# A change to a kernel

A Trainium2 kernel in raw Bass. Each change is traced through the code before it is run; then its result is given, and at the end why.

## The inputs

From the reference program:

~~~python
D_MODEL = 1024
BATCH = 1
SEQ = 256
DEPTH = 2
MLA_HEADS = 4
QK_NOPE_DIM = 128
QK_ROPE_DIM = 64
QK_HEAD_DIM = QK_NOPE_DIM + QK_ROPE_DIM
V_HEAD_DIM = 128
Q_LORA_RANK = 256
KV_LORA_RANK = 128
ROPE_THETA = 10000.0
SB_HEADS = 4
SB_HEAD_DIM = 128
D_FF = 2816
CONV_WIDTH = 3
BLOCK_Q = 128
SUB = 16
N_SUB = BLOCK_Q // SUB
EPS = 1e-6
N_MOD = 6
MLA_WIDTH = MLA_HEADS * V_HEAD_DIM
SB_WIDTH = SB_HEADS * SB_HEAD_DIM
IN_SPLITS = (Q_LORA_RANK, KV_LORA_RANK, QK_ROPE_DIM, SB_WIDTH, SB_WIDTH, SB_WIDTH, D_MODEL, D_MODEL)
D_IN = sum(IN_SPLITS)
IN_SPLIT_POINTS = [sum(IN_SPLITS[:i + 1]) for i in range(len(IN_SPLITS) - 1)]
GRID_W = 64
CTX_LEN = 256
HEAD_DIM = 64
N_HEADS_A = 8
N_KV_A = 2
N_HEADS_B = 8
N_KV_B = 2
BRANCH_WIDTH = 512
CONV_K = 3
WINDOW = 128
Q_BLOCK = 128
N_BRANCH = 3
N_EXPERTS = 16
EXPERT_HIDDEN = 1024
CAPACITY_FACTOR = 2
ROPE_BASE = 10000.0
NEG_INF = -1e30
KV_A = N_KV_A * HEAD_DIM
KV_B = N_KV_B * HEAD_DIM
KV_END = 2 * KV_A + 2 * KV_B
def setup_inputs(seed=0):
    out = dict(first_inputs(seed))
    for name, value in second_inputs(seed + 1).items():
        if name != "x":
            out[name + "_2"] = value
    return out
def setup_inputs(seed=0):
    import zlib
    import numpy as np
    out = dict(_drawn_inputs(seed))
    spreads = {}
    factors = {'g_norm1': 7.918,
     'b_in': 6.365,
     'g_q_lat': 8.0,
     'g_kv_lat': 8.0,
     'g_q_head': 8.0,
     'g_k_head': 8.0,
     'g_norm2': 5.15,
     'b_conv': 5.183,
     'ctx_2': 2.939,
     'g_mix_2': 5.053,
     'g_ffn_2': 17.013,
     'qg_a_2': 38.721,
     'kg_a_2': 37.868,
     'qg_b_2': 50.464,
     'kg_b_2': 58.255,
     'sink_b_2': 8.0}
    for name, (base, spread) in spreads.items():
        noise = np.random.default_rng([zlib.crc32(name.encode()), seed]).standard_normal(out[name].shape)
        drawn = base * np.exp(spread * noise) if base else spread * noise
        out[name] = __import__('jax').numpy.asarray(drawn.astype(out[name].dtype))
    for name, factor in factors.items():
        out[name] = (out[name] * factor).astype(out[name].dtype)
    return out
~~~

## The kernel

This version passes the check below. Parts that the changes do not touch are left out, as marked.

~~~python
from contextlib import ExitStack
import numpy as np
import concourse.bass as bass
from concourse import mybir
F32 = mybir.dt.float32
I32 = mybir.dt.int32
U32 = mybir.dt.uint32
ALU = mybir.AluOpType
ACT = mybir.ActivationFunctionType
AX = mybir.AxisListType.X
P = 128
T = 256
D = 1024
KT = D // P
SLOTS = 6
CH = 4096
EPS = 1e-6
FF = 2816
FT = FF // P
H1 = 4
SC_MLA = 192 ** -0.5
SC_SB = 128 ** -0.5
HB = 8
SC_B = 64 ** -0.5
E = 16
CAP = 32
GROUP = 4
GROUPS = E // GROUP
BIG = -1e30
TRIPS = {"a0": 1, "b1": 2, "d0": 1, "e0": GROUPS, "d1": 1, "e1": GROUPS}
PHASES = ["a0", "b1", "d0", "e0", "d1", "e1"]
def each(name, n):
    return [(name, i) for i in range(n)]
def shares(phase, site, t=0):
    def part(name, i, js, streams):
        return [(name, 4 * i + j, s) for j in js for s in streams]
# ... lines 37 to 54 left out
def plan_up():
    return each("up", FT) + each("down", KT)
def plan_heads(n, scores, turn, value, early=(), before=(), after=()):
    out = list(scores(0)) + list(scores(1)) + list(early)
    for h in range(n):
        out += list(before if h == n - 1 else ()) + turn(h) + list(after if h == n - 1 else ())
        if h + 2 < n:
            out += scores(h + 2)
        out += value(h)
    return out
def mla_heads():
    return plan_heads(H1, lambda h: [("s", 2 * h), ("s", 2 * h + 1)], lambda h: [("turn", h)],
                      lambda h: [("mla_v", h)], early=[("gates", 0)], before=[("gates", 1)])
NORMED = each("kk", 2) + each("qa", 4) + each("qb", 4)
def pairs(layer):
    return [(s, p) for s in range(2 if layer == 0 else 1) for p in range(HB // 2)]
# ... lines 71 to 98 left out
def unit(layer, i):
    s, p = pairs(layer)[i // 4]
    return s, 2 * p + i % 2, i % 4 // 2
def branch_jobs(b, phase):
    return [x for t in range(KT) for x in ([("gate" + b, t)] if b == "c" or t >= 2 else []) + [("br" + b, t)]]
# ... lines 104 to 113 left out
    elif phase in ("d0", "d1"):
# ... lines 115 to 137 left out
        def branch_chunks(b):
            at = 4 * "abc".index(b)
            mine = [("own", 4 + i) if i < 8 else ("next", i - 8) for i in range(at, at + 4) if i < 8 or phase == "d0"]
            return [("gate" + b, 0)] + mine[0:1] + [("w" + b, 0)] + mine[1:2] + [("gate" + b, 1)] + mine[2:4]
# ... lines 142 to 147 left out
CHUNK_PLANS = {ph: plan_chunks(ph) for ph in PHASES}
CHUNKS = {ph: len(CHUNK_PLANS[ph]) for ph in PHASES}
assert all(CHUNKS[ph] % SLOTS == 0 for ph in PHASES if TRIPS[ph] > 1), CHUNKS
PLANS = {ph: plan(ph) for ph in PHASES}
NUMBER = {ph: {x: j for j, x in enumerate(PLANS[ph])} for ph in PHASES}
CONST = {}
ROUND = 12582912.0
TWO_PI = (6.28125, 0.0019350051879882812, 3.019916e-07)
PER = {
    "b1": {
        "sq_ready": 4, "root_ready": 5, "h_ready": 16, "act_step": 12, "log_ready": 1, "sb_ready": 4,
        "probs_ready": 8, "conv_ready": 22, "gate_ready": 22, "h_scaled": 16, "dve_step": 78, "product_done": 16,
# ... lines 160 to 169 left out
def constants():
    parts = []
    def put(name, a):
        CONST[name] = (sum(x.shape[1] for x in parts), a.shape[1])
        parts.append(a.astype(np.float32))
    i = np.arange(P)
# ... lines 176 to 189 left out
    put("freq", np.tile(freq, 4)[:, None])
    put("sign", np.tile(np.repeat([-1.0, 1.0], 32), 2)[:, None])
# ... lines 192 to 197 left out
    put("cos", np.tile(c.T, (4, 1)))
# ... lines 199 to 201 left out
NC_COLS = sum(w for _, w in CONST.values())
NC_FIRST = CONST["window"][0]
NC_BOTH = CONST["colhalf"][0]
NC_SECOND = NC_BOTH + NC_COLS - NC_FIRST
NC_ROOM = NC_FIRST + 1536
def layout(fields):
    at, out = 0, {}
    for name, w in fields:
        out[name] = (at, w)
        at += w
    return out, at
# ... lines 213 to 216 left out
class Book:
    def __init__(self, nc, ctx, per):
        self.nc, self.ctx, self.per = nc, ctx, per
        self.signals, self.engine, self.loop, self.seen, self.totals = [], None, None, {}, {}
    def semaphore(self, name):
        s = Signal(self, name)
        self.signals.append(s)
        return s
    def start(self, engine):
        if self.engine:
            self.totals[self.engine] = {s.name: (s.base + s.taken, s.all) for s in self.signals}
        self.engine, self.loop = engine, None
        for s in self.signals:
            s.base = s.taken = s.made = s.all = 0
    def enter(self, name, reg):
        self.loop = (name, reg)
        for s in self.signals:
            s.base, s.taken, s.made = s.base + s.taken, 0, 0
    def leave(self, name, trips):
        for s in self.signals:
            n = self.per.get((name, s.name), 0)
            assert not self.per or s.taken in (0, n), (self.engine, name, s.name, s.taken, n)
            if s.made:
                self.seen[name, s.name] = s.made
            s.base, s.taken, s.made = s.base + trips * n, 0, 0
        self.loop = None
class Signal:
    def __init__(self, book, name):
        self.book, self.name = book, name
        self.sem = book.ctx.enter_context(book.nc.semaphore(name))
        self.base = self.taken = self.made = self.all = 0
    def inc(self):
        self.made += 1
        self.all += 1 if not self.book.loop else TRIPS[self.book.loop[0]]
        return self.sem, 1
    def take(self, n=1):
        self.taken += n
        if self.book.loop:
            name, reg = self.book.loop
            return self.sem, reg * self.book.per.get((name, self.name), 1) + (self.base + self.taken)
        return self.sem, self.base + self.taken
    def skip(self, n=1):
        self.taken += n
class Rings:
    def __init__(self, nc, ctx):
        self.banks = [ctx.enter_context(nc.psum_tensor(f"bank{b}", [P, 512], F32)) for b in range(8)]
        self.full_sem = [ctx.enter_context(nc.semaphore(f"bank{b}_full")) for b in range(8)]
        self.free_sem = [ctx.enter_context(nc.semaphore(f"bank{b}_free")) for b in range(8)]
        self.slot_full = [ctx.enter_context(nc.semaphore(f"slot{s}_full")) for s in range(SLOTS)]
        self.slot_used = [ctx.enter_context(nc.semaphore(f"slot{s}_used")) for s in range(SLOTS)]
    def phase(self, name, reg=0):
        self.name, self.reg = name, reg
        self.job0 = self.chunk0 = 0
        for ph in PHASES[:PHASES.index(name)]:
            self.job0 += TRIPS[ph] * len(PLANS[ph]) // 8
            self.chunk0 += TRIPS[ph] * CHUNKS[ph]
    def use(self, job, i):
        j = NUMBER[self.name][job, i]
        return j % 8, self.reg * (len(PLANS[self.name]) // 8) + (self.job0 + j // 8 + 1)
    def bank(self, job, i=0):
        return self.banks[NUMBER[self.name][job, i] % 8]
    def full(self, job, i=0):
        b, n = self.use(job, i)
        return self.full_sem[b], n
    def free(self, job, i=0):
        b, n = self.use(job, i)
        return self.free_sem[b], n
    def filled(self, job, i=0):
        return self.full_sem[NUMBER[self.name][job, i] % 8], 1
    def freed(self, job, i=0):
        return self.free_sem[NUMBER[self.name][job, i] % 8], 1
    def chunk(self, name, i=0):
        return self.chunk0 + CHUNK_PLANS[self.name].index((name, i))
    def loaded(self, c):
        return self.slot_full[c % SLOTS], self.reg * (16 * (CHUNKS[self.name] // SLOTS)) + 16 * (c // SLOTS + 1)
    def evac(self, job, i=0):
        b, n = self.use(job, i)
        return self.free_sem[b], n + 1
def two_stacks(nc, weights, const, par1, par2, c_rows, x_cols, positions, out, per):
    ctx = ExitStack()
    with ctx:
        def sb(name, shape, dt=F32):
            return ctx.enter_context(nc.sbuf_tensor(name, shape, dt))
        book = Book(nc, ctx, per)
        R = Rings(nc, ctx)
        ring = sb("ring", [P, SLOTS, CH])
        cst = sb("cst", [P, NC_ROOM])
        pars1 = sb("pars1", [P, 2, N1])
        pars2 = sb("pars2", [P, 2, N2])
        p1 = sb("p1", [P, N1])
        crow = sb("crow", [P, 3, D])
# ... lines 308 to 311 left out
        X = sb("X", [P, KT, 2 * T])
        h = sb("h", [P, KT, 2 * T])
        WORK = 15360
        work = sb("work", [P, WORK])
        def const_of(name, j=0, w=None):
            at, width = CONST[name]
            if at >= NC_FIRST:
                at += NC_BOTH - NC_FIRST
            w = w or width
            return cst[:, at + j * w:at + (j + 1) * w]
        ident, ones, block64 = const_of("ident", 0, P), const_of("ones"), const_of("block64")
        swap32, swap64, tri = const_of("swap32"), const_of("ident")[:, 64:192], const_of("tri")
        colhalf = [const_of("colhalf")[:, 64 * j:64 * j + P] for j in range(2)]
        def slots_of(a, s):
            return a.rearrange("p (e r) -> p e r", r=64)[:, :, 32 * s:32 * s + 32]
        def q1(name, j=0, w=1):
            at, _ = PAR1[name]
            return p1[:, at + j:at + j + w]
        def q2(layer, name, j=0, w=1):
            at, _ = PAR2[name]
            return pars2[:, layer, at + j:at + j + w]
        def area(at, *shape):
            n = int(np.prod(shape))
            assert at + n <= WORK, (at, shape)
            a = work[:, at:at + n]
            if len(shape) == 2:
                a = a.rearrange("p (a b) -> p a b", a=shape[0])
            if len(shape) == 3:
                a = a.rearrange("p (a b c) -> p a b c", a=shape[0], b=shape[1])
            return a
        qf, kf = area(0, 6, T), area(1536, 6, T)
# ... lines 343 to 347 left out
        vmla = area(14080, 2, 512)
        krw, lat = h[:, 0, T:2 * T], h[:, 1:4, T:2 * T]
        latsq = h[:, 4:7, T:2 * T]
        vsb = X[:, 0:4, T:2 * T]
# ... lines 352 to 358 left out
        spent = area(14080, D)
        room = cst[:, NC_FIRST:NC_FIRST + 1536]
        trig = room[:, 0:512].rearrange("p (a b) -> p a b", a=2)
        kf2, kg2 = area(0, 2, 512), area(1024, 2, 512)
# ... lines 363 to 370 left out
        xs2c, uc, tc = area(11264, 2, 512), area(12288, 2, 512), area(13312, 2, 512)
        tmp2 = area(14336, 2, 512)
        sig2 = cst[:, NC_SECOND:NC_SECOND + 1024].rearrange("p (a b) -> p a b", a=2)
        rtmp = cst[:, NC_SECOND + 1024:NC_SECOND + 1024 + T]
        assert NC_SECOND + 1024 + T <= NC_ROOM
        spent2 = crow[:, 0]
        raw2 = [kf2[:, 0], kf2[:, 1]] + [f[:, j] for f in (qf2, qb2) for j in range(4)]
        topm, sums, sinks, parts, nsink = (small[:, 8 * j:8 * j + 8] for j in range(5))
        htok = area(0, 4, D)
        wk, vals, seli = area(4096, T), area(4352, 64), area(4416, 64)
        aff = area(4480, 2, 32)
        lg = area(4544, 4, 16)
        eidx = sb("eidx", [P, CAP], U32)
        idxc, gatec = area(4608, 2, GROUPS), area(4616, 2, GROUPS)
        og = area(4632, 2, T)
        pk = area(5144, 4, (GROUPS + 1) * P)
        xs = area(7704, KT, 2 * P)
        sge, ae = area(9752, 2, 512), area(10776, 2, 512)
        hte = area(11800, 2, 512)
        ye = area(12824, 2, D)
        eachrow = area(12824, 32, CAP)
        names = ("sq_ready", "root_ready", "h_scaled", "h_ready", "act_step", "dve_step", "log_ready",
                 "softplus_ready", "lat_ready", "q_scaled", "k_scaled", "sb_ready", "q_ready", "k_ready", "top_ready",
                 "probs_ready", "probs_normed", "merged_ready", "conv_ready", "gate_ready", "hid_ready", "c_ready", "product_done",
                 "angle_ready", "rows_ready", "picked_ready", "egate_ready", "logits_ready", "affinities_ready",
                 "slots_ready", "parts_ready", "values_ready", "first_gate")
        (sq_ready, root_ready, h_scaled, h_ready, act_step, dve_step, log_ready, softplus_ready,
         lat_ready, q_scaled, k_scaled, sb_ready, q_ready, k_ready, top_ready, probs_ready, probs_normed,
         merged_ready, conv_ready, gate_ready, hid_ready, c_ready, product_done, angle_ready, rows_ready, picked_ready,
         egate_ready, logits_ready, affinities_ready, slots_ready, parts_ready, values_ready, first_gate) = [book.semaphore(n) for n in names]
        c_in, const_in, par_in, x_in, second_in, pos_in, out_done = [ctx.enter_context(nc.semaphore(n)) for n in (
            "c_in", "const_in", "par_in", "x_in", "second_in", "pos_in", "out_done")]
        vrow = room[0:1, 512:1536].rearrange("p (a b) -> p a b", a=2)
        posi = area(1280, T).bitcast(I32)
        csig = area(2048, 6, 512)
        craw = area(5120, 3 * D)[0:1]
        ang = area(0, 5, T)
        block = ctx.enter_context(nc.Block())
        @block.sync
        def _(sp_):
            book.start("SP")
            sp_.dma_start(craw, c_rows).then_inc(c_in, 16)
            sp_.dma_start(cst[:, 0:NC_FIRST], const[:, 0:NC_FIRST]).then_inc(const_in, 16)
            for s in range(SLOTS):
                sp_.dma_start(ring[:, s, :], weights[s]).then_inc(R.slot_full[s], 16)
                if s == 1:
                    sp_.dma_start(X[:, :, 0:T], x_cols[:, 0]).then_inc(x_in, 16)
                    sp_.dma_start(pars1[:, :, :], par1[:, :, 0:N1]).then_inc(par_in, 16)
                    sp_.dma_start(vrow[:, :, :], par1[0:1, :, N1:N1 + 512]).then_inc(par_in, 16)
            rounds = weights.shape[0] // SLOTS
            with sp_.Fori(1, rounds) as i:
                for s in range(SLOTS):
                    sp_.wait_ge(R.slot_used[s], i)
                    sp_.dma_start(ring[:, s, :], weights[bass.ds(i * SLOTS + s, 1)].rearrange("a p c -> (a p) c"))\
                       .then_inc(R.slot_full[s], 16)
            R.phase("e1", GROUPS - 1)
            sp_.wait_ge(*R.evac("scat", KT - 1))
            sp_.dma_start(out, X[:, :, 0:T]).then_inc(out_done, 16)
            sp_.wait_ge(out_done, 16)
        @block.gpsimd
        def _(pool):
            pool.dma_start(posi[:, :], positions.partition_broadcast(P)).then_inc(pos_in, 16)
            R.phase("b1", 0)
            pool.wait_ge(*R.evac("lat", 3))
            pool.dma_start(pars2[:, :, :], par2).then_inc(second_in, 16)
            R.phase("b1", 1)
            pool.wait_ge(*R.evac("br", KT - 1))
            pool.dma_start(X[:, :, T:2 * T], x_cols[:, 1]).then_inc(second_in, 16)
            pool.dma_start(cst[:, NC_BOTH:NC_SECOND], const[:, NC_FIRST:NC_COLS]).then_inc(second_in, 16)
        @block.tensor
        def _(pe):
            book.start("PE")
            used = []
            def mm(o, l, r, start, stop, signal=None, turn=False):
                ins = nc.tensor.matmul(o, l, r, start=start, stop=stop, is_transpose=True) if turn else \
                    nc.tensor.matmul(o, l, r, start=start, stop=stop)
                if signal is not None:
                    ins.then_inc(*signal)
                elif used:
                    ins.then_inc(R.slot_used[used.pop(0) % SLOTS], 1)
            def product(job, i, groups):
                pe.wait_ge(*R.free(job, i))
                last = len(groups) - 1
                for g, (cols, terms) in enumerate(groups):
                    for n, (l, r) in enumerate(terms):
                        end = n == len(terms) - 1
                        mm(cols, l, r, n == 0, end, R.filled(job, i) if end and g == last else None)
            def turned(job, i, pieces):
                pe.wait_ge(*R.free(job, i))
                for n, (cols, src) in enumerate(pieces):
                    k = src.shape[0]
                    mm(cols, src, ident[0:k, 0:k], True, True,
                       R.filled(job, i) if n == len(pieces) - 1 else None, turn=True)
            def tile_of(c, k, j, w=512):
                return ring[:, c % SLOTS, k * w + j * P:k * w + (j + 1) * P]
            def sumsq(job, nt):
                pe.wait_ge(*R.free(job))
                bank = R.bank(job)
                for k in range(KT):
                    if k % 4 == 0:
                        pe.wait_ge(*sq_ready.take())
                    mm(bank[:, 0:nt], ones, h[:, k, 0:nt], k == 0, k == KT - 1, R.filled(job) if k == KT - 1 else None)
            def from_h(job, i, c, j, nt, streams=0):
                pe.wait_ge(*R.free(job, i))
                bank = R.bank(job, i)
                for k in range(KT):
                    if streams:
                        pe.wait_ge(*h_ready.take(streams))
                    mm(bank[:, 0:nt], tile_of(c, k, j), h[:, k, 0:nt], k == 0, k == KT - 1,
                       R.filled(job, i) if k == KT - 1 else None)
            def first_stack(L):
                sumsq("ss1", T)
                pe.wait_ge(*R.loaded(R.chunk("lat")))
                for j in range(4):
                    from_h("lat", j, R.chunk("lat"), j, T, 1 if j == 0 else 0)
                used.append(R.chunk("lat"))
                low, vs = R.chunk("low"), R.chunk("vsb")
                for job in ("qsb", "ksb"):
# ... lines 489 to 493 left out
                    if job == "qsb":
                        bank = R.bank("sslat")
                        pe.wait_ge(*R.evac("lat", 3))
                        product("sslat", 0, [(bank[:, 0:T], [(ones, latsq[:, 0]), (ones, latsq[:, 1])]),
                                             (bank[:, T:512], [(ones, latsq[:, 2])])])
# ... lines 499 to 504 left out
                pe.wait_ge(*lat_ready.take())
                base = ring[:, low % SLOTS, :]
                for j in range(6):
                    product("q", j, [(R.bank("q", j)[:, 0:T], [(base[:, k * 768 + j * P:k * 768 + (j + 1) * P],
                                                                lat[:, k]) for k in range(2)])])
                for j in range(4):
                    product("k", j, [(R.bank("k", j)[:, 0:T], [(base[:, 1536 + j * P:1536 + (j + 1) * P], lat[:, 2])])])
                for i in range(2):
                    product("vmla", i, [(R.bank("vmla", i)[:, :], [(lat[:, 2, i * P:(i + 1) * P],
                                                                    base[:, 2048:2560])])])
                used.append(low)
                def head_squares(job, s0, rope):
                    for m in range(2):
                        bank = R.bank(job, m)
                        product(job, m, [(bank[:, j * T:(j + 1) * T], [(ones, sq[:, s0 + 2 * m + j]), (const_of("rowhalf", j, P), sq[:, rope[m]])])
                                         for j in range(2)])
                    bank = R.bank(job, 2)
                    product(job, 2, [(bank[:, m * T:(m + 1) * T], [(colhalf[0], sq[:, s0 + 2 * m]),
                                                                   (colhalf[1], sq[:, s0 + 2 * m + 1]),
                                                                   (block64, sq[:, rope[m]])]) for m in range(2)])
# ... lines 525 to 529 left out
                for i in range(2):
                    terms = [(h[:, k, i * P:(i + 1) * P], ring[:, vs % SLOTS, k * 512:(k + 1) * 512]) for k in range(KT)]
                    terms.append((ones[0:1, :], vrow[:, bass.ds(L, 1), :].rearrange("p a n -> p (a n)")))
                    product("vsb", i, [(R.bank("vsb", i)[:, :], terms)])
                used.append(vs)
# ... lines 535 to 553 left out
                def both_gates(t):
                    cm, cs = R.chunk("gm", t // 4), R.chunk("gs", t // 4)
                    if t % 4 == 0:
                        pe.wait_ge(*R.loaded(cm))
                        pe.wait_ge(*R.loaded(cs))
                    bank = R.bank("gates", t)
                    product("gates", t, [(bank[:, n * T:(n + 1) * T], [(tile_of(c, k, t % 4), h[:, k, 0:T]) for k in range(KT)])
                                         for n, c in enumerate((cm, cs))])
                    if t % 4 == 3:
                        used.extend((cm, cs))
# ... lines 564 to 589 left out
                for t in range(KT):
                    if t >= 2:
                        both_gates(t)
                    if t == 0:
                        pe.wait_ge(*R.loaded(wm))
                        pe.wait_ge(*R.loaded(ws))
                        pe.wait_ge(*R.evac("mla_v", H1 - 1))
                    bank = R.bank("br", t)
                    product("br", t, [(bank[:, n * T:(n + 1) * T], [(tile_of(c, k, t, 1024), y[:, k]) for k in range(4)])
                                      for n, (c, y) in enumerate(((wm, ymla), (ws, ysb)))])
                used.extend((wm, ws))
# ... lines 601 to 631 left out
            def flush():
                for i in range(8):
                    if ("pad", i) in NUMBER[R.name]:
                        pe.wait_ge(*R.free("pad", i))
                        while used:
                            mm(R.bank("pad", i)[:, 0:1], ones, ones[:, 0:1], True, True)
                        pe.sem_inc(*R.filled("pad", i))
                        pe.sem_inc(*R.freed("pad", i))
                assert not used
# ... lines 641 to 653 left out
            def dense(layer):
                nt = 2 * T if layer == 0 else T
                sumsq("ss1", 2 * T)
                for job, i in dense_jobs(layer):
# ... lines 658 to 664 left out
                    elif job == "vv":
                        bank = R.bank("vv", i)
                        groups = []
                        for j in range(2):
                            tok = 2 * i + j
                            rhs = [ring[:, kv % SLOTS, k * 512:(k + 1) * 512].rearrange("p (a c n) -> p a c n", a=2, c=2)[:, :, 1]
                                   for k in range(KT)]
                            groups.append((bank[:, j * 256:(j + 1) * 256].rearrange("p (a n) -> p a n", a=2),
# ... lines 673 to 770 left out
            def gate(b, t, nt):
                c = R.chunk("gate" + b, t // 4)
                if t % 4 == 0:
                    pe.wait_ge(*R.loaded(c))
                from_h("gate" + b, t, c, t % 4, nt)
                if t % 4 == 3:
                    used.append(c)
            def branch(b, t, nt):
                w = R.chunk("w" + b)
                if t == 0:
                    pe.wait_ge(*R.loaded(w))
                    pe.wait_ge(*(R.evac("cb", 3) if b == "c" else R.evac("val" + b, nt // T * HB // 2 - 1)))
                product("br" + b, t, [(R.bank("br" + b, t)[:, 0:nt], [(tile_of(w, k, t, 1024), y2[b][:, k, 0:nt]) for k in range(4)])])
                if t == KT - 1:
                    used.append(w)
            def gather(d, nt, first):
                slots = R.bank("xs", d)[:, 0:2 * P].rearrange("p (e r) -> p e r", r=64)
                product("xs", d, [(slots[:, :, 32 * s:32 * s + 32], [
                    (htok[:, 2 * s + i, d * P:(d + 1) * P], pk[:, 2 * s + i, bass.ds(first, P)].rearrange("p (e r) -> p e r", r=32))
                    for i in range(2)]) for s in range(nt // T)])
# ... lines 791 to 808 left out
                def hidden(e):
                    pe.wait_ge(*R.evac("eu", e))
                    turned("eh", e, [(R.bank("eh", e)[:, j * P:(j + 1) * P], ae[:, e % 2, j * P:(j + 1) * P]) for j in range(4)])
# ... lines 812 to 844 left out
            for b in range(8):
                pe.sem_inc(R.free_sem[b], 1)
            pe.wait_ge(const_in, 16)
            pe.wait_ge(c_in, 16)
            R.phase("a0")
            for j in range(6):
                product("row", j, [(R.bank("row", j)[:, :], [(ones[0:1, :], craw[:, 512 * j:512 * j + 512])])])
            flush()
            with pe.Fori(0, 2) as L:
                book.enter("b1", L)
                R.phase("b1", L)
                first_stack(L)
                book.leave("b1", 2)
            for layer in range(2):
                R.phase(f"d{layer}")
                dense(layer)
                with pe.Fori(0, GROUPS) as g:
                    book.enter(f"e{layer}", g)
                    R.phase(f"e{layer}", g)
# ... lines 864 to 866 left out
        def _(act):
            book.start("ACT")
            A = nc.scalar.activation
            def logs_and_exps():
                nc.scalar.preload_act_table_set("natural_log_exp_and_others")
            def exps():
                nc.scalar.preload_act_table_set("exp_and_others")
            def sigmoids():
                nc.scalar.preload_act_table_set("sigmoid_and_others")
            def settle(ins):
                ins.then_inc(*act_step.inc())
                act.wait_ge(*act_step.take())
            def squares(nt):
                for half in range(2):
                    A(h[:, 4 * half:4 * half + 4, 0:nt], X[:, 4 * half:4 * half + 4, 0:nt], ACT.Square)\
                        .then_inc(*sq_ready.inc())
            def root(m, r, t):
                settle(A(r, m, ACT.Ln))
                settle(A(r, r, ACT.Exp, scale=-0.5))
                A(t, r, ACT.Square).then_inc(*root_ready.inc())
            def shifts(tile0, nt):
                for k in range(KT):
                    for s in range(nt // T):
                        act.wait_ge(*h_scaled.take())
                        A(h[:, k, s * T:(s + 1) * T], h[:, k, s * T:(s + 1) * T], ACT.Identity,
                          bias=mod[:, tile0 + k, s:s + 1]).then_inc(*h_ready.inc())
            def first_stack():
# ... lines 894 to 897 left out
                for j in range(4):
                    act.wait_ge(*R.full("lat", j))
                    bank = R.bank("lat", j)[:, 0:T]
                    A(lat[:, j] if j < 3 else krw, bank, ACT.Identity, bias=q1("b_lat", j))
                    A(latsq[:, j] if j < 3 else sq[:, 10], bank, ACT.Square, bias=q1("b_lat", j)).then_inc(*R.freed("lat", j))
                for job, to in (("qsb", qsb), ("ksb", ksb)):
                    for j in range(4):
# ... lines 905 to 928 left out
                def both_gates(t):
                    act.wait_ge(*R.full("gates", t))
                    if t >= 2:
                        act.wait_ge(*R.evac("br", t - 2))
                    bank, func = R.bank("gates", t), ACT.Sigmoid if t else ACT.Identity
                    A(sig1[:, t % 2, 0:T], bank[:, 0:T], func, bias=q1("b_gm", t))
                    A(sig1[:, t % 2, T:512], bank[:, T:512], func, bias=q1("b_gs", t)).then_inc(*R.freed("gates", t))
# ... lines 936 to 1054 left out
            def gate(b, t, nt):
                act.wait_ge(*R.full("gate" + b, t))
                if t >= 2:
                    act.wait_ge(*R.evac("br" + b, t - 2))
                elif b == "b":
                    act.wait_ge(*R.evac("bra", KT - 2 + t))
                A(sig2[:, t % 2, 0:nt], R.bank("gate" + b, t)[:, 0:nt], ACT.Tanh, scale=0.5).then_inc(*R.freed("gate" + b, t))
            def experts(layer):
                def gated(e):
                    act.wait_ge(*R.full("eg", e))
                    A(sge[:, e % 2], R.bank("eg", e)[:, :], ACT.Sigmoid).then_inc(*egate_ready.inc())
                def hidden(e):
                    act.wait_ge(*R.full("eh", e))
                    A(hte[:, e % 2], R.bank("eh", e)[:, :], ACT.Copy).then_inc(*R.freed("eh", e))
                def answers(e):
                    act.wait_ge(*R.full("ey", e))
                    for n in range(2):
                        for s in range(1 if layer else 2):
                            ins = A(ye[32 * e:32 * e + 32, s, 512 * n:512 * n + 512],
                                    R.bank("ey", e)[64 * n + 32 * s:64 * n + 32 * s + 32, :], ACT.Copy)
                    ins.then_inc(*R.freed("ey", e))
                gated(0)
                for e in range(1, GROUP):
                    hidden(e - 1)
                    gated(e)
                    answers(e - 1)
                hidden(GROUP - 1)
                answers(GROUP - 1)
            R.phase("a0")
            for j in range(6):
                act.wait_ge(*R.full("row", j))
                A(csig[:, j], R.bank("row", j)[:, :], ACT.Sigmoid).then_inc(*c_ready.inc())
            for n in range(2):
                act.wait_ge(*angle_ready.take())
                A(trig[:, n], ang[:, 1 + n], ACT.Sin).then_inc(*root_ready.inc())
            act.wait_ge(x_in, 16)
            act.wait_ge(par_in, 32)
            logs_and_exps()
            with act.Fori(0, 2) as L:
                book.enter("b1", L)
                R.phase("b1", L)
                first_stack()
                book.leave("b1", 2)
            act.wait_ge(second_in, 48)
            for layer in range(2):
                R.phase(f"d{layer}")
                dense(layer)
                with act.Fori(0, GROUPS) as g:
                    book.enter(f"e{layer}", g)
                    R.phase(f"e{layer}", g)
                    experts(layer)
                    book.leave(f"e{layer}", GROUPS)
                R.phase(f"e{layer}", GROUPS - 1)
                logs_and_exps()
                act.wait_ge(*R.evac("scat", KT - 1))
        @block.vector
        def _(dve):
            book.start("DVE")
            TS, TT, STT = nc.vector.tensor_scalar, nc.vector.tensor_tensor, nc.vector.scalar_tensor_tensor
            def settle(ins):
                ins.then_inc(*dve_step.inc())
                dve.wait_ge(*dve_step.take())
            def wide(a, n=2):
                return a.unsqueeze(1).to_broadcast([P, n, a.shape[1]])
            def modulate(jobs, junk, L=None):
                for n, (name, t, s) in enumerate(jobs):
                    c = R.chunk(name, t // 4)
                    if n == 0 or jobs[n - 1][1] // 4 != t // 4:
                        dve.wait_ge(*R.loaded(c))
                    if R.name in ("a0", "b1"):
                        row = crow[:, 0] if L is None or name == "own" else \
                            crow[:, bass.ds(L * (1 + s), 1)].rearrange("p a d -> p (a d)")
                    else:
                        row = crow[:, 1 + s]
                    to = mod_next if name == "next" else mod
                    tile = ring[:, c % SLOTS, (t % 4) * D:(t % 4 + 1) * D]
                    first = n + 1 < len(jobs) and jobs[n + 1][1] == t
                    ins = STT(junk[:, :] if first else tile, tile, 1.0, row, ALU.mult, ALU.mult, accum_out=to[:, t, s:s + 1])
# ... lines 1133 to 1136 left out
                    if (n == len(jobs) - 1 or jobs[n + 1][1] // 4 != t // 4) and t % 4 == 3:
                        ins.then_inc(R.slot_used[c % SLOTS], 1)
            def biased(b_ada, t0, n):
                settle(TT(mod[:, t0:t0 + n], mod[:, t0:t0 + n], b_ada[:, t0:t0 + n].unsqueeze(2).to_broadcast([P, n, 2]), ALU.add))
            def modulation(b_ada, g):
                settle(TT(mod[:, 0:16], mod_next[:, 0:16], b_ada[:, 0:16].unsqueeze(2).to_broadcast([P, 16, 2]), ALU.add))
                gain(g, 8)
            def gain(g, tile0):
                settle(STT(gains[:, :, :], mod[:, tile0:tile0 + 8], 1.0, g.unsqueeze(2).to_broadcast([P, KT, 2]), ALU.add, ALU.mult))
            def mean(m, bank, n, job, i=0):
                return TS(m, bank, 1.0 / n, EPS, ALU.mult, ALU.add)
            def newton(m, r, t):
                dve.wait_ge(*root_ready.take())
                settle(STT(t, t, -0.5, m, ALU.mult, ALU.mult))
                settle(STT(r, t, 1.5, r, ALU.add, ALU.mult))
            def norm(job, m, r, t, nt):
                dve.wait_ge(*R.full(job))
                mean(m, R.bank(job)[:, 0:nt], D, job).then_inc(*R.freed(job))
                dve.wait_ge(*R.evac(job))
                newton(m, r, t)
                for k in range(KT):
                    for s in range(nt // T):
                        STT(h[:, k, s * T:(s + 1) * T], X[:, k, s * T:(s + 1) * T], gains[:, k, s:s + 1],
                            r[:, s * T:(s + 1) * T], ALU.mult, ALU.mult).then_inc(*h_scaled.inc())
            def residual(job, tile0, streams):
                for t in range(KT):
                    dve.wait_ge(*R.full(job, t))
                    for s in range(streams):
                        c = slice(s * T, (s + 1) * T)
                        ins = STT(X[:, t, c], R.bank(job, t)[:, c], mod[:, tile0 + t, s:s + 1], X[:, t, c], ALU.mult, ALU.add)
                    ins.then_inc(*R.freed(job, t))
                dve.wait_ge(*R.evac(job, KT - 1))
            def first_stack(L):
                settle(nc.vector.tensor_copy(p1[:, :], pars1[:, bass.ds(L, 1), :].rearrange("p a n -> p (a n)")))
                modulation(q1("b_ada", 0, 48), q1("g1", 0, 8))
                norm("ss1", ms[:, 0], rs[:, 0], sq[:, 0], T)
                modulate(shares("b1", "first"), spent)
                dve.wait_ge(*R.full("sslat"))
                mean(ms[:, 0], R.bank("sslat")[:, 0:T], 256, "sslat")
# ... lines 1176 to 1178 left out
                for j in range(3):
                    ins = STT(lat[:, j], lat[:, j], q1("g_qlat", j) if j < 2 else q1("g_kvlat"), rs[:, j // 2], ALU.mult, ALU.mult)
                ins.then_inc(*lat_ready.inc())
                modulate(shares("b1", "second"), spent)
                for i in range(H1):
                    dve.wait_ge(*R.full("z", i))
# ... lines 1185 to 1219 left out
                def scores(i):
                    n, u = (i % 2 + 1) * P, i % 4
                    mask = const_of("causal")[:, T - n:T]
                    dve.wait_ge(*R.full("s", i))
                    STT(sc1[:, u, 0:n], R.bank("s", i)[:, 0:n], SC_MLA, mask, ALU.mult, ALU.add).then_inc(*R.freed("s", i))
                    dve.wait_ge(*R.evac("s", i))
                    settle(nc.vector.tensor_reduce(small[:, u:u + 1], sc1[:, u, 0:n], AX, ALU.max))
                    TS(small[:, 4 + u:5 + u], small[:, u:u + 1], -1.0, None, ALU.mult).then_inc(*top_ready.inc())
                def normed(i):
                    n, u = (i % 2 + 1) * P, i % 4
                    dve.wait_ge(*probs_ready.take())
                    settle(nc.vector.reciprocal(small[:, 12 + u:13 + u], small[:, 8 + u:9 + u]))
                    TS(sc1[:, u, 0:n], sc1[:, u, 0:n], small[:, 12 + u:13 + u], None, ALU.mult).then_inc(*probs_normed.inc())
# ... lines 1233 to 1237 left out
                for t in range(KT):
                    dve.wait_ge(*R.full("br", t))
                    dve.wait_ge(*(R.evac("gates", t) if t else first_gate.take()))
                    TT(tmp1[:, t % 2], R.bank("br", t)[:, :], sig1[:, t % 2], ALU.mult).then_inc(*R.freed("br", t))
                    dve.wait_ge(*R.evac("br", t))
                    TT(merged1[:, t], tmp1[:, t % 2, 0:T], tmp1[:, t % 2, T:512], ALU.add).then_inc(*merged_ready.inc())
                biased(q1("b_ada", 0, 48), 16, 24)
# ... lines 1245 to 1247 left out
                def convolve(p):
                    dve.wait_ge(*R.full("up", p))
                    dve.wait_ge(*conv_ready.take())
                    bank, cv = R.bank("up", p), conv1[:, p % 3]
                    for back in (1, 2):
                        for half in range(2):
                            o = half * T
                            ins = STT(cv[:, o + back:o + T], bank[:, o:o + T - back], q1("cw", (2 - back) * 2 * FT + half * FT + p),
                                      cv[:, o + back:o + T], ALU.mult, ALU.add)
                        if back == 1:
                            settle(ins)
                    ins.then_inc(*R.freed("up", p))
                def gated(p):
                    cv = conv1[:, p % 3]
                    dve.wait_ge(*gate_ready.take())
                    dve.wait_ge(*R.evac("up", p))
                    settle(TT(cv[:, 0:T], cv[:, 0:T], sg1[:, p % 2], ALU.mult))
                    TT(hid[:, p], cv[:, 0:T], cv[:, T:512], ALU.mult).then_inc(*hid_ready.inc())
                for p in range(FT):
                    convolve(p)
                    if p:
                        gated(p - 1)
                    modulate(shares("b1", "up", p), spent, L)
                gated(FT - 1)
                biased(q1("b_ada", 0, 48), 40, 8)
                residual("down", 40, 1)
            def turn_tile(f, job, j):
                dve.wait_ge(*R.full(job, j))
                TT(rtmp[:, :], R.bank(job, j)[:, 0:T], const_of("sin"), ALU.mult).then_inc(*R.freed(job, j))
                settle(TT(f, f, const_of("cos"), ALU.mult))
                dve.wait_ge(*R.evac(job, j))
                return TT(f, f, rtmp[:, :], ALU.add)
# ... lines 1280 to 1394 left out
            def settle_to(ins, signal):
                ins.then_inc(*signal.inc())
                dve.wait_ge(*signal.take())
            def merge(b, t, nt):
                dve.wait_ge(*R.full("br" + b, t))
                dve.wait_ge(*R.evac("gate" + b, t))
                to = merged2[:, t, 0:nt] if b == "a" else tmp2[:, t % 2, 0:nt]
                STT(to, sig2[:, t % 2, 0:nt], 1.0, R.bank("br" + b, t)[:, 0:nt], ALU.add, ALU.mult).then_inc(*R.freed("br" + b, t))
                if b != "a":
                    dve.wait_ge(*R.evac("br" + b, t))
                    ins = TT(merged2[:, t, 0:nt], merged2[:, t, 0:nt], tmp2[:, t % 2, 0:nt], ALU.add)
                    if b == "b":
# ... lines 1407 to 1410 left out
            def gathered(nt):
                for d in range(KT):
                    dve.wait_ge(*R.full("xs", d))
                    if nt == 2 * T:
                        ins = nc.vector.tensor_copy(xs[:, d], R.bank("xs", d)[:, 0:2 * P])
                    else:
                        ins = nc.vector.tensor_copy(slots_of(xs[:, d], 0), slots_of(R.bank("xs", d)[:, 0:2 * P], 0))
                    ins.then_inc(*R.freed("xs", d))
            def experts(layer, g):
                nt = 2 * T if layer == 0 else T
                for s in range(nt // T):
                    ins = TS(og[:, s], const_of("iota"), idxc[:, s, bass.ds(g, 1)], gatec[:, s, bass.ds(g, 1)], ALU.is_equal, ALU.mult)
                ins.then_inc(*picked_ready.inc())
                for e in range(GROUP):
# ... lines 1425 to 1433 left out
            R.phase("a0")
            for j in range(6):
                dve.wait_ge(*c_ready.take())
                TT(crow[:, j // 2, 512 * (j % 2):512 * (j % 2) + 512], R.bank("row", j)[:, :], csig[:, j], ALU.mult)\
                    .then_inc(*R.freed("row", j))
            dve.wait_ge(*R.evac("row", 5))
            dve.wait_ge(const_in, 16)
            dve.wait_ge(pos_in, 16)
            settle(nc.vector.tensor_copy(ang[:, 0], posi[:, :]))
            settle(TS(ang[:, 0], ang[:, 0], const_of("freq"), None, ALU.mult))
            for n, (turns, start) in enumerate(((0.25, np.pi / 2), (0.0, 0.0))):
                k, a = ang[:, 3], ang[:, 1 + n]
                settle(TS(k, ang[:, 0], 1 / (2 * np.pi), turns, ALU.mult, ALU.add))
                settle(TS(k, k, ROUND, None, ALU.add))
                settle(TS(k, k, ROUND, None, ALU.subtract))
                settle(STT(a, k, -TWO_PI[0], ang[:, 0], ALU.mult, ALU.add))
                settle(STT(a, k, -TWO_PI[1], a, ALU.mult, ALU.add))
                settle(STT(a, k, -TWO_PI[2], a, ALU.mult, ALU.add))
                settle(TS(a, a, start, None, ALU.add))
                TS(a, a, 3.1415925, -3.1415925, ALU.min, ALU.max).then_inc(*angle_ready.inc())
            dve.wait_ge(*root_ready.take(2))
            settle(TS(trig[:, 1], trig[:, 1], const_of("sign"), None, ALU.mult))
            modulate(shares("a0", ""), spent)
            dve.wait_ge(par_in, 32)
            dve.wait_ge(x_in, 16)
            with dve.Fori(0, 2) as L:
                book.enter("b1", L)
                R.phase("b1", L)
                first_stack(L)
                book.leave("b1", 2)
            dve.wait_ge(second_in, 48)
            for layer in range(2):
                R.phase(f"d{layer}")
                dense(layer)
                with dve.Fori(0, GROUPS) as g:
                    book.enter(f"e{layer}", g)
                    R.phase(f"e{layer}", g)
                    experts(layer, g)
                    book.leave(f"e{layer}", GROUPS)
        book.start("end")
        return book.seen, book.totals
def feature_cols(v):
    v = np.asarray(v)
    return v.reshape(*v.shape[:-1], -1, P).transpose(v.ndim, *range(v.ndim))
def chunked(w, cols):
    k = w.shape[0] // P
    return w.reshape(k, P, -1, cols).transpose(2, 1, 0, 3).reshape(-1, P, k * cols)
def padded(a):
    out = np.zeros((a.shape[0], P, CH), a.dtype)
    out[:, :, :a.shape[2]] = a
    return out
def chunks_of(i, stack, l):
    out = {}
    def put(name, a):
        out.update({(name, n): c for n, c in enumerate(a)})
    if stack == 1:
        w = i["w_in"][l]
        put("lat", chunked(np.concatenate([w[:, 0:448], w[:, 384:448]], 1), 512))
        for name, a in (("qsb", 448), ("ksb", 960), ("vsb", 1472)):
            put(name, chunked(w[:, a:a + 512], 512))
        uq = i["w_uq"][l].reshape(256, 4, 192)
# ... lines 1495 to 1517 left out
def stream(i):
    ada = [np.asarray(a).T.reshape(12, 4, P, D).transpose(0, 2, 1, 3).reshape(12, P, CH) for a in (*i["w_ada"], *i["w_ada_2"])]
    out = [ada[0][0:4]]
    for phase, l, stack in (("b1", 0, 1), ("b1", 1, 1), ("d0", 0, 2), ("e0", 0, 0), ("d1", 1, 2), ("e1", 1, 0)):
        if stack:
            named = chunks_of(i, stack, l)
# ... lines 1524 to 1534 left out
def params(i):
    f = feature_cols
    b = i["b_in"]
    lat = np.concatenate([b[:, 0:448], b[:, 384:448]], 1)
    heads = lambda g: np.concatenate([f(g[:, :128]), f(np.concatenate([g[:, 128:], g[:, 128:]], 1))], -1)
    flat = lambda a: a.reshape(P, 2, -1)
    one = [f(i["b_ada"]), f(i["g_norm1"]), f(lat), f(b[:, 448:960]), f(b[:, 960:1472]), f(b[:, 1984:3008]),
           f(b[:, 3008:4032]), f(i["g_q_lat"]), f(i["g_kv_lat"]), heads(i["g_q_head"]), heads(i["g_k_head"]), f(i["g_norm2"]),
           flat(f(i["w_conv"])), f(i["b_conv"]), np.broadcast_to(b[None, :, 1472:1984], (P, 2, 512))]
# ... lines 1544 to 1548 left out
def kernel(**inputs):
    import concourse.bacc as bacc
    from concourse.bass_utils import run_bass_kernel_spmd as run
    i = {k: np.asarray(v) for k, v in inputs.items()}
    one, two = params(i)
    streams = np.stack([i["x"][0], i["ctx_2"][0]])
    arrays = {
        "weights": stream(i), "const": constants(), "par1": one, "par2": two, "c_rows": np.stack([i["c"][0], i["c_2"][0], i["c_ctx_2"]]),
        "x_cols": streams.reshape(2, T, KT, P).transpose(3, 0, 2, 1), "positions": i["positions"],
    }
    arrays = {k: np.ascontiguousarray(v) for k, v in arrays.items()}
    def program(per):
        nc = bacc.Bacc("TRN2", target_bir_lowering=False, num_devices=1, dynamic_dma_scratch_size=4096)
        args = [nc.dram_tensor(k, v.shape, mybir.dt.from_np(v.dtype), kind="ExternalInput").ap() for k, v in arrays.items()]
        out = nc.dram_tensor("out", (P, KT, T), F32, kind="ExternalOutput").ap()
        return nc, two_stacks(nc, *args, out, per)
# ... lines 1565 to 1568 left out
~~~

## The check

Each version is built for the chip and then run in the instruction-level simulator with its race detector on. The run must end, and the outputs must be finite and agree with the reference within bounds. A version can fail by a data race, a semaphore race, a deadlock, NaN or inf, wrong values, a read of memory that it has not written, or a refusal by the build. The simulator fills memory that was never written with NaN and refuses most reads of bytes that still belong to an earlier tile. The race detector takes semaphore waits and drains, with what follows from them, as order. Queue order serves between TensorE's matmuls and transposes, except in the row-tile case below; on another engine it does not order a compute instruction's write after an earlier compute instruction's read, whatever the distance. It also counts as data races, when nothing orders them, two engines on one PSUM bank and 32-partition quadrant, reads included; two matmuls from different row tiles of one tiling mode into one bank and quadrant; and two Pool instructions in which different Q7 cores both read or both write the same 16 partitions, the cores being counted from each operand's start partition. A wait on an engine's compute instruction covers its earlier compute instructions. Most reads of SBUF or PSUM bytes last written under another tensor's name are refused, padding included.

## Change 1, to the kernel above

~~~diff
--- before.py
+++ after.py
@@ -398,8 +398,8 @@
          lat_ready, q_scaled, k_scaled, sb_ready, q_ready, k_ready, top_ready, probs_ready, probs_normed,
          merged_ready, conv_ready, gate_ready, hid_ready, c_ready, product_done, angle_ready, rows_ready, picked_ready,
          egate_ready, logits_ready, affinities_ready, slots_ready, parts_ready, values_ready, first_gate) = [book.semaphore(n) for n in names]
-        c_in, const_in, par_in, x_in, second_in, pos_in, out_done = [ctx.enter_context(nc.semaphore(n)) for n in (
-            "c_in", "const_in", "par_in", "x_in", "second_in", "pos_in", "out_done")]
+        c_in, const_in, par_in, x_in, second_in, pos_in, pars2_in, out_done = [ctx.enter_context(nc.semaphore(n)) for n in (
+            "c_in", "const_in", "par_in", "x_in", "second_in", "pos_in", "pars2_in", "out_done")]
         vrow = room[0:1, 512:1536].rearrange("p (a b) -> p a b", a=2)
         posi = area(1280, T).bitcast(I32)
         csig = area(2048, 6, 512)
@@ -411,15 +411,15 @@
             book.start("SP")
             sp_.dma_start(craw, c_rows).then_inc(c_in, 16)
             sp_.dma_start(cst[:, 0:NC_FIRST], const[:, 0:NC_FIRST]).then_inc(const_in, 16)
-            for s in range(SLOTS):
+            for s in range(0, SLOTS, 2):
                 sp_.dma_start(ring[:, s, :], weights[s]).then_inc(R.slot_full[s], 16)
-                if s == 1:
+                if s == 0:
                     sp_.dma_start(X[:, :, 0:T], x_cols[:, 0]).then_inc(x_in, 16)
                     sp_.dma_start(pars1[:, :, :], par1[:, :, 0:N1]).then_inc(par_in, 16)
                     sp_.dma_start(vrow[:, :, :], par1[0:1, :, N1:N1 + 512]).then_inc(par_in, 16)
             rounds = weights.shape[0] // SLOTS
             with sp_.Fori(1, rounds) as i:
-                for s in range(SLOTS):
+                for s in range(0, SLOTS, 2):
                     sp_.wait_ge(R.slot_used[s], i)
                     sp_.dma_start(ring[:, s, :], weights[bass.ds(i * SLOTS + s, 1)].rearrange("a p c -> (a p) c"))\
                        .then_inc(R.slot_full[s], 16)
@@ -430,13 +430,15 @@
         @block.gpsimd
         def _(pool):
             pool.dma_start(posi[:, :], positions.partition_broadcast(P)).then_inc(pos_in, 16)
-            R.phase("b1", 0)
-            pool.wait_ge(*R.evac("lat", 3))
-            pool.dma_start(pars2[:, :, :], par2).then_inc(second_in, 16)
-            R.phase("b1", 1)
-            pool.wait_ge(*R.evac("br", KT - 1))
-            pool.dma_start(X[:, :, T:2 * T], x_cols[:, 1]).then_inc(second_in, 16)
-            pool.dma_start(cst[:, NC_BOTH:NC_SECOND], const[:, NC_FIRST:NC_COLS]).then_inc(second_in, 16)
+            for s in range(1, SLOTS, 2):
+                pool.dma_start(ring[:, s, :], weights[s]).then_inc(R.slot_full[s], 16)
+            pool.dma_start(pars2[:, :, :], par2).then_inc(pars2_in, 16)
+            rounds = weights.shape[0] // SLOTS
+            with pool.Fori(1, rounds) as i:
+                for s in range(1, SLOTS, 2):
+                    pool.wait_ge(R.slot_used[s], i)
+                    pool.dma_start(ring[:, s, :], weights[bass.ds(i * SLOTS + s, 1)].rearrange("a p c -> (a p) c"))\
+                        .then_inc(R.slot_full[s], 16)
         @block.tensor
         def _(pe):
             book.start("PE")
@@ -1095,7 +1097,10 @@
                 R.phase("b1", L)
                 first_stack()
                 book.leave("b1", 2)
-            act.wait_ge(second_in, 48)
+            nc.scalar.dma_start(X[:, :, T:2 * T], x_cols[:, 1]).then_inc(second_in, 16)
+            nc.scalar.dma_start(cst[:, NC_BOTH:NC_SECOND], const[:, NC_FIRST:NC_COLS]).then_inc(second_in, 16)
+            act.wait_ge(second_in, 32)
+            act.wait_ge(pars2_in, 16)
             for layer in range(2):
                 R.phase(f"d{layer}")
                 dense(layer)
@@ -1461,7 +1466,8 @@
                 R.phase("b1", L)
                 first_stack(L)
                 book.leave("b1", 2)
-            dve.wait_ge(second_in, 48)
+            dve.wait_ge(second_in, 32)
+            dve.wait_ge(pars2_in, 16)
             for layer in range(2):
                 R.phase(f"d{layer}")
                 dense(layer)
~~~

### Trace

1. The diff, hunk by hunk.
- A semaphore `pars2_in` is added.
- SP loads only slots 0, 2, 4 of `ring`, in the opening loads and in the `Fori`. The `x_cols`/`par1` loads move from after slot 1 to after slot 0.
- The Pool block loses its two waits and the loads of X's second half and of `cst[:, NC_BOTH:NC_SECOND]`. It gains the odd-slot loads, an unguarded `pars2` load and a `Fori`.
- ACT issues the X and `cst` loads after its b1 loop, then waits for `second_in` 32 and `pars2_in` 16.
- DVE waits for the same two values.

2. Semaphore list: eight targets, eight names, in matching order. `names` holds 33, the rings 16 for banks and 12 for slots, and these 8, so 69 against the 256 that the Trainium skill gives. The list closes.

3. Slot coverage. `range(0, 6, 2)` gives 0, 2, 4 and `range(1, 6, 2)` gives 1, 3, 5, so each slot has one writer.
- Trip i=1: SP waits `slot_used[0] >= 1` and loads `weights[6]`; Pool waits `slot_used[1] >= 1` and loads `weights[7]`.
- Middle trip i=5: slot 3 waits for 5 and takes `weights[33]`.
- Last trip i=rounds-1: slot 5 takes index `rounds*6 - 1`, the last chunk.
- `loaded(c)` for c=7 asks slot 1 for `16 * (7 // 6 + 1)` = 32, which the opening load and trip 1 supply.
The numbers are the old ones.

4. Can two loads of one slot be in flight, so that partial increments satisfy a wait? The load of use i waits for `slot_used[s] >= i`. That increment comes from the consumer of use i-1, which has already waited for the full multiple of 16. Increments to a slot therefore never overlap. The Trainium skill's DMA page warns about two DMAs in flight on one semaphore; here there is one per slot.

5. Can the split make a cycle? Formerly a load of slot 1 also stood behind the wait for slot 0 in the same trip. Now each issuer waits only for its own three slots, a subset of the old waits in the same relative order. Pool waits for nothing between its opening loads and its `Fori`. `pars2_in` is reached without any consumer, and the ACT loads do not depend on Pool's later trips. Both `Fori` loops end when the last chunk's predecessor has been used. No instruction gains a dependence that closes a cycle.

6. Is a ring load legal on Pool? A DMA from GpSimd is software-generated, and plain copies are allowed. Source and destination are both F32, so there is no cast. The transfer is 128 partitions of 4096 * 4 = 16384 contiguous bytes. The DRAM offset comes from Pool's own loop register, as SP's comes from SP's. As to the descriptor carveout, the old Pool queue carried X's second half as 128 * 8 = 1024 runs of 1 KiB, while a ring chunk is 128 long rows. How the builder charges `dynamic_dma_scratch_size=4096` is not shown. The Trainium skill does not say how that argument maps to outstanding DMAs, so a small doubt remains.

7. `pars2` now arrives at the start instead of after `evac("lat", 3)` of trip 0. Does anything use those bytes earlier? It is its own `sb("pars2", [P, 2, N2])`, and the printed lines touch it only through `q2` and this DMA. `craw`, `ang`, `csig` and `posi` are `area` views of `work`; `p1` and `pars1` are separate tensors. Lines 308 to 311 and 352 to 370 are left out, so an alias there cannot be excluded, but none is printed. Its readers follow `pars2_in >= 16` on ACT and DVE.

8. X's second half is the sharpest place. `vsb = X[:, 0:4, T:2 * T]` holds first-stack values, and the old load waited for `evac("br", KT - 1)` in trip 1. The new load has no wait of its own. Is ACT's position late enough? The printed DVE code runs the `br` loop, then `convolve(p)` for 22 tiles, each of which takes `conv_ready`, and `gated(p)`, which takes `gate_ready`. PER gives both as 22 per trip in b1. ACT must therefore have produced 22 conv and 22 gate signals before leaving its loop.

9. Does ACT thereby know that DVE is past `br` 7? ACT's up code is left out. Its conv signal comes from reading the `up` bank, which needs PE's fill. PE fills `up` 21 only after `R.free`, which is the release of the use eight jobs before. With 22 consecutive ups that use is `up` 13, released by DVE's `convolve(13)`, which DVE runs after `br` 7. The rule that a wait on a compute instruction covers the engine's earlier compute instructions then carries PE's `vsb` reads and DVE's accesses before `br` 7 to ACT. What this chain rests on unseen is only that ACT waits for a full bank before reading it.

10. Could a use after `br` touch X's second half? The old Pool load ran from `br` 7 of trip 1, alongside the ups and downs, without a further guard. The new one runs later in the same interval. DVE's `residual("down", 40, 1)` writes `X[:, t, 0:256]`; the DMA writes columns 256 to 511. These are disjoint.

11. The `cst` load covers `NC_BOTH:NC_SECOND`, overwriting `colhalf`; `room`, where `trig` and `vrow` lie, begins only at `NC_FIRST`, after `NC_SECOND`. `colhalf` is read by PE in `head_squares`, `vrow` by PE for `vsb`, and `trig` by the rotations. The printed uses precede `br`, so step 9's chain orders them. ACT's own writes of `trig` in a0 were settled by DVE through `root_ready.take(2)`, and ACT has since waited behind DVE. `sig2` and `rtmp` begin at or after `NC_SECOND`. No conflict shows.

12. Completion counts. `second_in` gets 16 + 16 = 32 and both waiters ask for 32, the full total, so no partial sum passes. `pars2_in` has one DMA and a wait of 16. PE has no such wait; its first d0 step, `sumsq`, takes `sq_ready`, which ACT's `squares` raises after both of its waits. That orders PE's later reads of `h`.

13. The new neighbours on ACT are legal: a plain DMA from the ACT queue is hardware-generated, with 8 runs per partition, 64 per engine, far below 65,535. The start order on SP moves `x_in` and `par_in` one chunk earlier; the waits for 16 and 32 are unchanged. The PER counts belong to Book signals, none of which is added.

14. Weighing: no fault was met. The riskiest access is ACT's unguarded overwrite of `X[:, :, T:2 * T]` and the first-stack constants. It is closed by ACT's place after `first_stack()`, with `ins.then_inc(*R.freed("up", p))` on DVE reaching ACT through PE's later fills. Residual doubt lies in the left-out aliases and the Pool scratch. The forecast is that the version passes.

Verdict before the run: it passes the check (chance of passing: 85 in 100).

### Result

The version passed the check. It also gave the right result on a Trainium2 chip.

## Why change 1 passed

A near version failed with a semaphore race:

~~~text
SemaphoreRace: DVE (I-6730) waits for semaphore $166 pos_in >= 16, which can be met by Pool (I-96) (incremented it to 16) and also by Pool (I-100) (incremented it to 32): on hardware the wait may pass after either.
~~~

From that version to this one:

~~~diff
--- before.py
+++ after.py
@@ -399,6 +399,6 @@
          merged_ready, conv_ready, gate_ready, hid_ready, c_ready, product_done, angle_ready, rows_ready, picked_ready,
          egate_ready, logits_ready, affinities_ready, slots_ready, parts_ready, values_ready, first_gate) = [book.semaphore(n) for n in names]
-        c_in, const_in, par_in, x_in, second_in, pos_in, out_done = [ctx.enter_context(nc.semaphore(n)) for n in (
-            "c_in", "const_in", "par_in", "x_in", "second_in", "pos_in", "out_done")]
+        c_in, const_in, par_in, x_in, second_in, pos_in, pars2_in, out_done = [ctx.enter_context(nc.semaphore(n)) for n in (
+            "c_in", "const_in", "par_in", "x_in", "second_in", "pos_in", "pars2_in", "out_done")]
         vrow = room[0:1, 512:1536].rearrange("p (a b) -> p a b", a=2)
         posi = area(1280, T).bitcast(I32)
@@ -433,5 +433,5 @@
             for s in range(1, SLOTS, 2):
                 pool.dma_start(ring[:, s, :], weights[s]).then_inc(R.slot_full[s], 16)
-            pool.dma_start(pars2[:, :, :], par2).then_inc(pos_in, 16)
+            pool.dma_start(pars2[:, :, :], par2).then_inc(pars2_in, 16)
             rounds = weights.shape[0] // SLOTS
             with pool.Fori(1, rounds) as i:
@@ -1101,5 +1101,5 @@
             nc.scalar.dma_start(cst[:, NC_BOTH:NC_SECOND], const[:, NC_FIRST:NC_COLS]).then_inc(second_in, 16)
             act.wait_ge(second_in, 32)
-            act.wait_ge(pos_in, 32)
+            act.wait_ge(pars2_in, 16)
             for layer in range(2):
                 R.phase(f"d{layer}")
@@ -1468,5 +1468,5 @@
                 book.leave("b1", 2)
             dve.wait_ge(second_in, 32)
-            dve.wait_ge(pos_in, 32)
+            dve.wait_ge(pars2_in, 16)
             for layer in range(2):
                 R.phase(f"d{layer}")
~~~

The easiest place to break was the completion count of the `pars2` load, which Pool now issues at the start with nothing ordering it after the `posi` load. DVE waits in a0 with `dve.wait_ge(pos_in, 16)` before it copies `posi`. In the near version `pars2` also ended in `.then_inc(pos_in, 16)`, so two unordered DMAs raised one semaphore. The message says that wait can be met by Pool (I-96) or by Pool (I-100); these are the `posi` and `pars2` loads, the only two in the Pool block that raise `pos_in` there.

The line that keeps it right is `pool.dma_start(pars2[:, :, :], par2).then_inc(pars2_in, 16)`, with `pars2_in` waited at 16 on ACT and DVE. `pos_in` then has one producer, and 16 means `posi` has landed. The Trainium skill's DMA page supports the rule: two DMAs in flight on one semaphore can fill each other's count.

In the kernel before the change `pars2` raised `second_in`, behind `pool.wait_ge(*R.evac("lat", 3))`, and its consumers waited for the full 48. The two loads left on `second_in` are likewise waited only at their full 32.

The other risk, ACT's load over `X[:, :, T:2 * T]`, follows ACT's whole b1 loop.

The trace in hindsight. The forecast was right. Step 12 decided it: `pars2_in` "has one DMA and a wait of 16", and `second_in` is awaited only at its full 32. Step 4 asked the shared-semaphore question for the ring slots only; the trace never noted that `pos_in` keeps a single producer, which is the point the near run tests.

Recounted: 69 semaphores, `weights[33]` at i=5 for slot 3, 32 for chunk 7, 64 descriptors of data per engine for X: these numbers hold. Step 7 misstates the cuts: of lines 352 to 370, the four from `spent` to `kf2` are printed, and 343 to 347 are left out as well. Step 9's "only" is too strong, since PE's `up` code is left out too. Neither slip touches the forecast.

Steps 7, 8, 9 and 11 rested partly on left-out aliases and on left-out ACT and PE lines. The pass settles, for the simulator, the Pool scratch doubt of step 6 and shows no race from the early `pars2` load or the X overwrite; the result also reports a right answer on a chip.

To carry over. When a DMA loses the wait that held it back, check that its completion semaphore is not also raised by another DMA, unordered with it, that can be in flight while someone waits for a partial total; give it its own semaphore or wait only for the full sum.
